# A change to a kernel

A Trainium2 kernel in raw Bass. Each change is traced through the code before it is run; then its result is given, and at the end why.

## The inputs

From the reference program:

~~~python
D_MODEL = 1024
BATCH = 1
SEQ = 256
DEPTH = 1
CTX_LEN = 256
GRID_W = 64
D_FOURIER = D_MODEL // 2
FOURIER_GROUPS = 4
FOURIER_GROUP_DIM = D_FOURIER // FOURIER_GROUPS
D_REC = D_MODEL - D_FOURIER
REC_HEADS = 4
REC_HEAD_DIM = D_REC // REC_HEADS
CHUNK = 64
SUB_CHUNK = 16
N_EXPERTS = 16
EC_CAPACITY_FACTOR = 2
D_EXPERT = 2816
NORM_EPS = 1e-6
D_IN = D_FOURIER + 5 * D_REC
N_ADA = 6
HEAD_DIM = 64
N_ATTN_HEADS = (D_MODEL // 2) // HEAD_DIM
ATTN_WIDTH = N_ATTN_HEADS * HEAD_DIM
MOBA_BLOCK = 256
MOBA_TOPK = 3
Q_CHUNK = 128
SGU_WIDTH = D_MODEL // 2
N_SGU_GROUPS = 8
SGU_GROUP_DIM = SGU_WIDTH // N_SGU_GROUPS
SGU_CHUNK = 128
D_FF = 4 * D_MODEL
N_MOD = 6
IN_WIDTH = 3 * ATTN_WIDTH + 2 * SGU_WIDTH + 2 * D_MODEL
EPS = 1e-6
_first_inputs = second_inputs
_narrow_inputs = second_inputs
DEPTH_3 = 2
N_ATT_HEADS = 8
ATT_WIDTH = N_ATT_HEADS * HEAD_DIM
N_CONV_GROUPS = 8
CONV_WIDTH = 512
MIX_WIDTH = ATT_WIDTH + CONV_WIDTH
IN_COLS = 4 * ATT_WIDTH + 4 * CONV_WIDTH
def setup_inputs(seed=0):
    out = dict(first_inputs(seed))
    for name, value in second_inputs(seed + 1).items():
        if name != "x":
            out[name + "_2"] = value
    for name, value in third_inputs(seed + 2).items():
        if name != "x":
            out[name + "_3"] = value
    return out
def setup_inputs(seed=0):
    import zlib
    import numpy as np
    out = dict(_drawn_inputs(seed))
    spreads = {}
    factors = {'ctx': 2.885,
     'c_ctx': 3.389,
     'g_mix': 4.074,
     'lb_logits': 3.625,
     'g_rec': 7.449,
     'g_ffn': 3.747,
     'b_ada_3': 8.0,
     'pre_norm_g_3': 7.95,
     'rel_bias_3': 8.0,
     'post_norm_g_3': 8.0}
    for name, (base, spread) in spreads.items():
        noise = np.random.default_rng([zlib.crc32(name.encode()), seed]).standard_normal(out[name].shape)
        drawn = base * np.exp(spread * noise) if base else spread * noise
        out[name] = jnp.asarray(drawn.astype(out[name].dtype))
    for name, factor in factors.items():
        out[name] = (out[name] * factor).astype(out[name].dtype)
    return out
~~~

## The kernel

This version passes the check below. Parts that the changes do not touch are left out, as marked.

~~~python
from contextlib import ExitStack
import numpy as np
import concourse.bass as bass
from concourse import mybir
F32 = mybir.dt.float32
F32R = mybir.dt.float32r
I32 = mybir.dt.int32
ALU = mybir.AluOpType
ACT = mybir.ActivationFunctionType
AX_X = mybir.AxisListType.X
P = 128
T = 256
NT = T // P
D = 1024
KD = D // P
# ... lines 16 to 19 left out
F_EXP = 2816
CG = 4
FJ = F_EXP // CG
FC = F_EXP // P
ATT = 8
# ... lines 25 to 27 left out
WCOL = 384
UNIT = KD * WCOL
RING = 4
HI = 4
ADA_PASS = 3072
ADA_J = ADA_PASS // CG
# ... lines 34 to 54 left out
        at, k = CCOL[name]
# ... lines 56 to 86 left out
SLOTS_ALL = 12
PAIR_AT = ((10, 11), (8, 9), (6, 7), (2, 3), (0, 1))
SINGLE_AT = (4, 5)
EXPERT = [("gate", 0, 2, 10), ("gate", 2, 2, 8), ("gate", 4, 2, 6), ("gate", 6, 2, 2),
          ("up", 0, 2, 0), ("up", 2, 1, 4), ("up", 3, 1, 5), ("up", 4, 2, 10), ("up", 6, 2, 8),
          ("down", 0, 6, 6), ("down", 6, 3, 4), ("down", 9, 6, 2), ("down", 15, 6, 0), ("down", 21, 1, 5)]
EXP_UNITS = len(EXPERT)
FIRST_CYCLE = len(PAIR_AT) + len(SINGLE_AT)
GATED = sum(w == "gate" for w, _, _, _ in EXPERT)
# ... lines 96 to 101 stand in the diff
                  [(i, THIRDS, k) for k, i in enumerate((8, 9, 10, 11, 14, 17, 20, 23))])
GATE_AT = 26
# ... lines 104 to 110 left out
PAIRS = ATT // 2
# ... lines 112 to 114 left out
class Plan:
# ... lines 116 to 119 left out
        self.last = [None] * SLOTS_ALL
        self.before = {}
        self.where = {}
        self.used = {}
        self.counts = {"unit_used": 0, "ada_used": 0}
        self.turn = 0
# ... lines 126 to 128 left out
    def unit(self, dmas=1, by="unit_used", at=None, pair=False):
        u = self.n
        self.n += 1
        if at is None:
            at = CYCLE[self.turn % RING]
            self.turn += 1
        self.where[u] = at
        both = (at, at + 1) if pair else (at,)
        self.before[u] = sorted({self.last[i] for i in both} - {None})
        for i in both:
            self.last[i] = u
        self.fill[at] += 16 * dmas
        self.ready[u] = self.fill[at]
        self.counts[by] += 1
        self.used[u] = by, self.counts[by]
        return u
# ... lines 145 to 154 left out
        self.splits.append(dict(u=u, col=col, w=w, done=done))
        return len(self.splits) - 1
    def dense(self, cols, kinds, turned=(), after=lambda i: None, flips=(), spare=(), order=None, pieces_of=None):
        pieces = []
        n = 0
        while n < cols // P:
            inside = any(a <= n < b for a, b in turned)
            end = min([cols // P] + [a for a, _ in turned if a > n])
            k = 2 if inside else min(WCOL // P, end - n)
            pieces.append((n, k, inside))
            n += k
        units = []
        for n, k, inside in [pieces[i] for i in order or range(len(pieces))]:
            first = pieces_of if not units else None
            u = self.unit(0 if first else 1)
            todo = [(n, which) for which in kinds(n)] if inside else \
                [e for i in range(n, n + k)
                 for e in [(i, which) for which in kinds(i)] + [(name, t) for m, name in flips if m == i for t in range(NT)]]
            parts = [self.split(u, i * P, k * P) for i in range(k)]
            for i, s in enumerate(parts if first else ()):
                self.splits[s]["landed"] = f"{first}{i}"
            assert not inside or parts[0] % 2 == 0
            items = [self.block(u, i == len(todo) - 1, flip=m, t=which) if isinstance(m, str) else
                     self.block(u, i == len(todo) - 1, n=m, turned=inside, src=which, col=(m - n) * P, s=parts[m - n])
                     for i, (m, which) in enumerate(todo)]
            assert "flip" not in items[-1]
            for it in items:
                it["bank"] = it["b"] % 4
                it["free"] = it["b"] - 3
            if len(units) == 1:
                for it, bank in zip(items[1:], spare):
                    it["bank"] = bank
                    it["free"] = 0
            for it in [it for it in items if "s" in it]:
                for j in range(2 if inside else 1):
                    self.splits[it["s"] + j]["done"] = it["done"]
            units.append(dict(u=u, c0=n * P, w=k * P, items=items))
            after(len(units) - 1)
        return units
def shares(units):
    n = sum(len(g["items"]) for g in units) - QKV - FIRST_HEAD - 2 * PAIRS - TAIL
    assert n % (PAIRS - 1) == 0
    return [n // (PAIRS - 1)] * (PAIRS - 1) + [0]
# ... lines 198 to 202 left out
def build(nc, inp, scratch, out):
    plan = Plan()
    ada = [[plan.unit() for _ in range(KD)]]
    ada.append(None)
    in1 = plan.dense(3072, lambda n: ["lat", "ctx"] if 8 <= n < 20 else ["lat"], [(8, 12)])
# ... lines 208 to 216 stand in the diff
        for i, (_, _, n, at) in enumerate(EXPERT):
            pair = at not in SINGLE_AT
            split_load = pair and e == 0 and i < FIRST_CYCLE
            if split_load:
# ... lines 221 to 226 stand in the diff
        u = plan.unit(2)
# ... lines 228 to 234 stand in the diff
        w = min(WCOL, D - c0)
        us = []
        for _ in range(FF // D):
            us.append(plan.unit())
        ns = range(c0 // P, (c0 + w) // P)
        at = []
        for u in us:
            at.append([])
            for n in ns:
                if u == us[-1]:
                    it = plan.block(u, n == ns[-1], n=n, col=n * P - c0)
                    at[-1].append((it, plan.split(u, n * P - c0, w, it["done"])))
                else:
                    at[-1].append((None, plan.split(u, n * P - c0, w, plan.step(u, n == ns[-1]))))
        ff2.append(dict(us=us, c0=c0, w=w, at=at, items=[it for it, _ in at[-1]]))
    in3, out3 = [], []
    for _ in range(LAYERS3):
# ... lines 252 to 256 left out
    with ctx:
        sems = {}
        def S(name):
            if name not in sems:
                sems[name] = ctx.enter_context(nc.semaphore(name))
            return sems[name]
        w_ready = [S(f"w_ready{i}") for i in range(SLOTS_ALL)]
# ... lines 264 to 276 left out
        mod = sb("mod", [P, 6, 24])
# ... lines 278 to 282 left out
        cols = sb("cols", [P, 8, KD])
        shx = sb("shx", [P, KD, 2])
        tail = sb("tail", [P, 776 + 1024])
        TMP = tail[:, 0:3 * UCOL].rearrange("p (a b) -> p a b", a=3)
# ... lines 287 to 312 left out
        def V(name, n=0, k=1):
            return vec[:, VCOL[name] + n:VCOL[name] + n + k]
# ... lines 315 to 348 left out
        SEL = ar(7 * K1, NT, EXPERTS, SLOTS)
# ... lines 350 to 371 left out
        ACC = tuple(ar((2 + i) * K1, 1024) for i in range(THIRDS))
# ... lines 373 to 375 left out
        SPACE = {0: ring_flat[:, 0:2 * UNIT], 2: ring_flat[:, 2 * UNIT:4 * UNIT], 4: w_raw[:, 0:UNIT], 5: ar(4 * K1, UNIT),
# ... lines 377 to 405 left out
        X_HI = x_parts[:, 0:2 * K1].rearrange("p (k t) -> p k t", k=KD)
        X_LO = x_parts[:, 2 * K1:4 * K1].rearrange("p (k t) -> p k t", k=KD)
# ... lines 408 to 416 left out
        S_IN2, S_FF1, S_IN3, GF2_IN2, GF2_IN3, MIX_COL = 0, 1, 2, 4, 5, 6
        def col(i, c):
            return cols[:, i, c:c + 1]
        def slot(u, *shape, of=None):
            n = 1
            for s in shape:
                n *= s
            a = SLOT[plan.where[u]][:, 0:n] if of is None else of[:, plan.where[u], 0:n]
            if len(shape) == 2:
                return a.rearrange("p (a b) -> p a b", a=shape[0])
            if len(shape) == 3:
                return a.rearrange("p (a b c) -> p a b c", a=shape[0], b=shape[1])
            return a
# ... lines 430 to 432 left out
        def _(sp):
            def used(u):
                name, n = plan.used[u]
                sp.wait_ge(S(name), n)
            def load(u, dst, src):
                for b in plan.before[u]:
                    used(b)
                sp.dma_start(dst, src).then_inc(w_ready[plan.where[u]], 16)
            def load_ada(p, which=range(KD)):
                w, h = [(inp["w_ada"][0], 0), (inp["w_ada"][0], 1), (inp["w_ada_2"][0], 0),
                        (inp["w_ada_2"][0], 1), (inp["w_ada_3"][0], 0), (inp["w_ada_3"][1], 0)][p]
                n = ADA_FIRST if p == 0 else ADA_PASS
                for kc in which:
                    u = ada[p][kc]
                    load(u, slot(u, n), w[kc * P:(kc + 1) * P, h * ADA_PASS:h * ADA_PASS + n])
            def load_dense(units, w, after=lambda i: None):
                view = w.rearrange("(k p) n -> p k n", p=P)
                for i, g in enumerate(units):
                    load(g["u"], slot(g["u"], KD, g["w"]), view[:, :, g["c0"]:g["c0"] + g["w"]])
                    after(i)
            sp.dma_start(X[:], inp["xT"]).then_inc(S("x_in"), 16)
            sp.dma_start(vec[:], inp["vec"]).then_inc(S("vec_in"), 16)
            sp.dma_start(const[:, 0:2 * P], inp["const"][:, 0:2 * P]).then_inc(S("small_in"), 16)
            sp.dma_start(CTX, inp["ctxT"]).then_inc(S("x_in"), 16)
            sp.dma_start(REL[0:33, :], inp["rel"]).then_inc(S("rel_in"), 16)
            sp.dma_start(OFFS[0:33, :], inp["offsets"]).then_inc(S("rel_in"), 16)
# ... lines 459 to 461 left out
            def thirds_until(item):
                while third_at[0] < len(THIRD_AT) and (third_at[0] < len(THIRD1) or
                                                       THIRD_AT[third_at[0] - len(THIRD1)][0] <= item):
                    n = third_at[0]
                    _, c, k = THIRD_AT[n]
                    c0 = ADA_PASS + 1024 * c if c < THIRDS else ADA_FIRST
                    if n >= len(THIRD1):
                        sp.wait_ge(S("first_used"), n - len(THIRD1) + 1)
                    sp.dma_start(THIRD1[n % len(THIRD1)], inp["w_ada"][0][k * P:(k + 1) * P, c0:c0 + 1024]).then_inc(
                        S(f"first_in{n % len(THIRD1)}"), 16)
                    third_at[0] += 1
            def after_in1(i):
                if i >= RING - 1:
                    thirds_until(used_item[i - RING + 1])
                if i == 2:
                    sp.dma_start(const[:, 2 * P:], inp["const"][:, 2 * P:]).then_inc(S("const_in"), 16)
                    sp.dma_start(WF, inp["w_fourier"][0].rearrange("g c d -> c g d")).then_inc(S("late_in"), 16)
                    sp.dma_start(WR[:], inp["w_router"][0].rearrange("(k p) e -> p k e", p=P)).then_inc(S("late_in"), 16)
# ... lines 480 to 485 left out
            load_ada(2, range(RING, KD))
            load_ada(3)
            load_dense(out1, inp["w_out"][0])
            wide = [inp[n].rearrange("a e (p k) f -> (a e) p (k f)", p=P) for n in ("w_exp_gate", "w_exp_up")]
            down = inp["w_exp_down"].rearrange("a e (p c) d -> (a e) p (c d)", p=P)
            def rows_of(e, i, first, n):
                what = EXPERT[i][0]
                if what == "down":
                    return down[e, :, first * D:(first + n) * D]
                return wide[what == "up"][e, :, first * F_EXP:(first + n) * F_EXP]
            def load_expert(e, i):
                _, first, n, at = EXPERT[i]
                w = D if EXPERT[i][0] == "down" else F_EXP
                load(exp0 + EXP_UNITS * e + i, SPACE[at][:, 0:n * w], rows_of(e, i, first, n))
            def load_half(i, h):
                _, first, _, at = EXPERT[i]
                before = [b for j, *b in halves if j == i]
                if before and before[0][h] is not None:
                    used(before[0][h])
                sp.dma_start(SPACE[at][:, UNIT * h:UNIT * h + F_EXP], rows_of(0, i, first + h, 1)).then_inc(w_ready[at], 16)
            sp.wait_ge(S("kt"), 4)
            load_half(0, 1)
            load_ada(4, range(1))
            sp.wait_ge(S("level"), LEVELS + 1)
            load_half(1, 1)
            sp.wait_ge(S("qk_ready"), LEVELS)
            sp.wait_ge(S("bias_stored"), 16 * ATT)
            load_half(2, 1)
            sp.wait_ge(S("s0"), 2)
            load_half(1, 0)
            sp.wait_ge(S("o_done"), HEADS)
            load_half(0, 0)
# ... lines 518 to 533 stand in the diff
                        load_expert(e, i)
            first = in2[0]
            for b in plan.before[first["u"]]:
                used(b)
            view = inp["w_in_2"][0].rearrange("(k p) n -> p k n", p=P)
            for it in first["items"]:
                c = it["col"]
# ... lines 541 to 553 stand in the diff
            def load_thirds(which):
                for n in which:
                    k, c = divmod(n, THIRDS)
                    if n >= len(THIRD):
                        sp.wait_ge(S("third_used"), n - len(THIRD) + 1)
                    sp.dma_start(THIRD[n % len(THIRD)], w_third[k * P:(k + 1) * P, 1024 * c:1024 * c + 1024]).then_inc(
                        S(f"third_in{n % len(THIRD)}"), 16)
            for i, g in enumerate(ff2):
                for b, u in enumerate(g["us"]):
                    load(u, slot(u, KD, g["w"]), v[b, :, :, g["c0"]:g["c0"] + g["w"]])
                    load_thirds(range(THIRDS * KD)[3 * (4 * i + b) - 6:][:3] if 4 * i + b >= 2 else ())
            for l in range(LAYERS3):
                load_dense(in3[l], inp["w_in_3"][l])
                load_dense(out3[l], inp["w_out_3"][l])
            for c in range(0, KD, 2):
                sp.wait_ge(S("x_final"), c + 2)
                sp.dma_start(out[:, c:c + 2, :], X[:, c:c + 2, :]).then_inc(S("stored"), 16)
            sp.wait_ge(S("stored"), 16 * KD // 2)
        @block.tensor
        def _(pe):
            def unit_ready(u):
                pe.wait_ge(w_ready[plan.where[u]], plan.ready[u])
            def count(ins, name):
                ins.then_inc(S(name), 1)
# ... lines 578 to 591 stand in the diff
                unit_ready(u)
                for j in range(CG):
                    m = pe.matmul(ps[32 * j:32 * j + 32, 6, :], conds[:, kc, :], slot(u, CG, 512)[:, j, :],
                                  start=(kc == 0), stop=(kc == KD - 1), skip_group_check=True)
                count(m, "unit_used")
            def first_turn():
                pe.wait_ge(S("rows_out"), 1)
                pick = ident.rearrange("p (j c) -> p j c", j=CG)[:, :, 0:4]
                for q in range(4):
                    m = pe.matmul(ps[:, 4, 16 * q:16 * q + 16], ROWS0[:, P * q:P * q + P], pick,
                                  start=True, stop=True, skip_group_check=True)
                count(m, "turned")
            def gate_sum():
                pe.wait_ge(S("brow_out"), 1)
                pe.wait_ge(S("first_used"), 1 + max(n for n, (_, c, _) in enumerate(THIRD_AT) if c == THIRDS))
# ... lines 607 to 610 left out
            def ada_sum(p, acc, by, n):
                pe.wait_ge(S("rows_out"), p)
                pe.wait_ge(S(by), n)
                for i in range(2):
                    for j in range(CG):
                        a = ADA_J * j + ADA_J // 2 * i
                        b = a + ADA_J // 2
                        while a < b:
                            c, o = divmod(a, 1024)
                            w = min(b - a, 1024 - o)
                            at = a - ADA_J * j - ADA_J // 2 * i
                            m = pe.matmul(ps[32 * j:32 * j + 32, 6 + i, at:at + w], ones[:, 0:32],
                                          acc[c][:, o:o + w], start=True, stop=True, skip_group_check=True)
                            a += w
                count(m, "ada_summed")
            def turn(p):
                pe.wait_ge(S("rows_out"), p + 1)
                if p > 0:
                    pe.wait_ge(S("mod_ready"), p)
                pick = ident.rearrange("p (j c) -> p j c", j=CG)[:, :, 0:4]
                for q in range(6):
                    m = pe.matmul(ps[:, 4, 16 * q:16 * q + 16], rows[:, q // 3, P * (q % 3):P * (q % 3) + P], pick,
                                  start=True, stop=True, skip_group_check=True)
                count(m, "turned")
            def parts(hi, lo, x_hi, x_lo):
                return (hi, x_hi), (lo, x_hi), (hi, x_lo)
            def k_outer(g, lo, src, first, ready, each, order):
# ... lines 638 to 641 left out
                for n, k in enumerate(order):
                    pe.wait_ge(S(ready), first + n + 1)
# ... lines 644 to 657 left out
            def dense_blocks(units, src, first, after=lambda i: None, ready="x_split", each=lambda k, i: None,
                             order=range(KD)):
                for gi, g in enumerate(units):
                    lo = slot(g["u"], KD, g["w"], of=ring_lo)
                    if gi == 0:
                        k_outer(g, lo, src, first, ready, each, order)
                        first = None
                        for it in g["items"]:
                            if it["last"]:
                                after(gi)
                            yield
                        continue
                    for it in g["items"]:
                        if "flip" in it:
                            flip(it, out_by(units, {"v": 11, "vs": 19}[it["flip"]]))
                            yield
                            continue
                        pe.wait_ge(S("w_split"), it["s"] + (2 if it["turned"] else 1))
                        if it["b"] >= 4:
                            pe.wait_ge(S("evacuated"), it["free"])
                        bank = it["bank"]
                        h = src(it)
                        i = it["s"] % HI
                        for t in range(NT if it["turned"] else 1):
                            for k in range(KD):
                                if it["turned"]:
                                    x = [a[:, k, P * t:P * t + P] for a in h]
                                    for j, (w, a) in enumerate(parts(w_hi[:, i:i + 2, k, :], lo[:, k, :], *x)):
                                        m = pe.matmul(ps[:, bank, 2 * P * t:2 * P * t + 2 * P], a, w,
                                                      start=(k == 0 and j == 0), stop=(k == KD - 1 and j == 2))
                                else:
                                    x = [a[:, k, :] for a in h]
                                    wl = lo[:, k, it["col"]:it["col"] + P]
                                    for j, (w, a) in enumerate(parts(w_hi[:, i, k, :], wl, *x)):
                                        m = pe.matmul(ps[:, bank, 0:a.shape[-1]], w, a, start=(k == 0 and j == 0),
                                                      stop=(k == KD - 1 and j == 2))
                        count(m, "unit_used" if it["last"] else "block_done")
# ... lines 695 to 702 stand in the diff
                inputs_split[0] += KD
                return inputs_split[0] - KD
# ... lines 705 to 762 left out
            def fill(k):
                for _ in range(k):
                    if todo:
                        p, kc = todo.pop(0)
# ... lines 767 to 797 left out
            for n in range(LEVELS):
# ... lines 799 to 802 left out
                if n < LEVELS - 1:
                    mm = 1 << n
                    for t in range(NT):
                        for h in range(HEADS):
                            for d in range(2):
                                half = 1 - d
# ... lines 809 to 812 left out
                else:
                    for h in range(HEADS):
                        for d in range(2):
                            m = pe.matmul(ps[:, base + d, P * h:P * h + P], KG[:, 4 * d + h, P * d:P * d + P],
                                          QG[:, 4 * d + h, P * (1 - d):P * (1 - d) + P], start=True, stop=True,
                                          skip_group_check=True)
# ... lines 819 to 853 left out
            ada_unit(4, 0)
            pe.wait_ge(S("o_diagonal"), 1)
# ... lines 856 to 864 stand in the diff
                for t in range(NT):
                    m = pe.matmul(ps[:, 4 + t, 0:16], H[:, k, P * t:P * t + P], WR[:, k, :],
# ... lines 867 to 871 left out
            count(m, "h_turned")
            pe.wait_ge(S("aff"), 1)
# ... lines 874 to 886 stand in the diff
                for t in range(NT):
# ... lines 888 to 894 stand in the diff
                    m = pe.transpose(ps[:, 6, P * t:P * t + P], PGRAW[:, t, :], ident)
                count(m, "gates")
# ... lines 897 to 905 left out
            def beside_first(i):
                if i == 0:
                    turn(4)
                if i == GATED:
                    pe.wait_ge(S("mod_ready"), 5)
            def expert(e, each=lambda i: None, more=True, later=1):
                pe.wait_ge(S("xcur"), e + 1)
                pe.wait_ge(S("hid_done"), e + 1)
                def landed(i):
                    pe.wait_ge(w_ready[EXPERT[i][3]], e * (16 * 2) + plan.ready[exp0 + EXP_UNITS * later + i] - later * 16 * 2)
                for i, (what, first, n, at) in enumerate(EXPERT):
                    if what == "down" and first == 0:
                        pe.wait_ge(S("hid_t"), e + 1)
                        pe.wait_ge(S("acc_done"), e + 1)
                    landed(i)
                    w = D if what == "down" else F_EXP
                    pitch = UNIT if i < FIRST_CYCLE and not later else w
                    for r in range(n):
                        k = first + r
                        if what == "down":
                            for j in range(CG):
                                a = pitch * r + T * j
                                m = pe.matmul(ps[32 * j:32 * j + 32, 4, 0:T], HIDT[:, k, :], SPACE[at][:, a:a + T],
                                              start=(k == 0), stop=(k == FC - 1), skip_group_check=True)
                            continue
                        bank = 0 if what == "gate" else 2
                        for h in range(2):
                            for j in range(CG):
                                a = pitch * r + FJ * j + FJ // 2 * h
                                m = pe.matmul(ps[32 * j:32 * j + 32, bank + h, 0:FJ // 2], XCUR[:, k, :],
                                              SPACE[at][:, a:a + FJ // 2], start=(k == 0), stop=(k == KD - 1),
                                              skip_group_check=True)
# ... lines 938 to 959 left out
            def attention(rest, units, QA, KA):
# ... lines 961 to 973 left out
                def turn_probs(h):
                    n = heads_done[0] + h
                    pe.wait_ge(S("probs"), n + 1)
                    if n >= 1:
                        pe.wait_ge(S("pt_out"), n)
# ... lines 979 to 983 left out
                def values(c):
                    n = heads_done[0] + 2 * c
                    pe.wait_ge(S("pt_out"), n + 2)
                    if c == 0:
                        pe.wait_ge(S("evacuated"), flipped_by(units, "v"))
                    if n >= 2:
                        pe.wait_ge(S("ao_out"), n // 2)
                    for kt in range(NT):
                        for i in range(2):
                            m = pe.matmul(ps[64 * i:64 * i + 64, 7, 0:T], VA[:, kt, P * c + 64 * i:P * c + 64 * i + 64],
                                          PT[:, i, T * kt:T * kt + T], start=(kt == 0), stop=(kt == 1),
                                          skip_group_check=True)
                    count(m, "ao")
                def blocks(k):
                    for _ in range(k):
# ... lines 999 to 1001 left out
                for c in range(PAIRS):
                    if c + 1 < PAIRS:
# ... lines 1004 to 1009 left out
                    blocks(shares(units)[c])
                blocks(TAIL)
# ... lines 1012 to 1017 stand in the diff
                for g in range(ATT):
                    r = 64 * (g % 2)
# ... lines 1020 to 1025 stand in the diff
                w = slot(g["u"], 2, 4, g["w"])
                for it in g["items"]:
                    pe.wait_ge(S("evacuated"), it["b"] - 3)
                    pe.wait_ge(S("sgu_read" if it["src"] == 0 else "sgo"), 1)
                    for k in range(4):
# ... lines 1031 to 1037 stand in the diff
                for b, u in enumerate(g["us"]):
                    lo = slot(u, KD, g["w"], of=ring_lo)
                    pe.wait_ge(S("ff_split"), KD * (b + 1))
                    for it, (_, s) in zip(g["items"], g["at"][b]):
# ... lines 1042 to 1044 left out
                        for k in range(KD):
                            wl = lo[:, k, it["col"]:it["col"] + P]
                            x = FF_HI[:, KD * b + k, :], FF_LO[:, KD * b + k, :]
                            for j, (w, a) in enumerate(parts(w_hi[:, s % HI, k, :], wl, *x)):
                                m = pe.matmul(ps[:, it["b"] % 4, 0:T], w, a, start=(b == 0 and k == 0 and j == 0),
# ... lines 1050 to 1058 stand in the diff
                column_sums(False)
        @block.scalar
        def _(act):
            made = {}
            def link(ins, name):
                made[name] = made.get(name, 0) + 1
                ins.then_inc(S(name), 1)
                act.wait_ge(S(name), made[name])
            def mark(ins, name):
# ... lines 1068 to 1074 stand in the diff
                mark(act.activation(rows[:, :, :], ps[:, 6:8, 0:ADA_J // 2], ACT.Copy), "rows_out")
            split_next = [0]
            def high_parts(end, group_end="end"):
                while split_next[0] < min(end, starts[group_end]):
                    s = split_next[0]
                    c = plan.splits[s]
                    if "landed" in c:
                        act.wait_ge(S(c["landed"]), 16)
                    else:
                        act.wait_ge(w_ready[plan.where[c["u"]]], plan.ready[c["u"]])
                    if s >= HI:
                        act.wait_ge(S(plan.splits[s - HI]["done"][0]), plan.splits[s - HI]["done"][1])
                    mark(act.activation(w_hi[:, s % HI, :, :], slot(c["u"], KD, c["w"])[:, :, c["col"]:c["col"] + P],
                                        ACT.Copy), "w_high")
                    split_next[0] += 1
            group = ["out1"]
# ... lines 1091 to 1099 left out
            def evacuate_scaled(it, dst, func=ACT.Identity, scale=1.0):
# ... lines 1101 to 1104 left out
                mark(act.activation(dst, TMP[:, it["b"] % 3, 0:T], func, scale=scale,
                                    bias=TMP[:, it["b"] % 3, at:at + 1]), "evacuated")
# ... lines 1107 to 1127 left out
            def modulate(dst, shift, src=XN, rooted=False, high=None):
# ... lines 1129 to 1134 left out
                for c in range(KD):
# ... lines 1136 to 1138 left out
                    else:
                        mark(act.activation(dst[:, c, :], src[:, c, :], ACT.Identity, scale=scl[:, a, c:c + 1],
                                            bias=shift[:, c:c + 1]), "modulated")
                        if high is not None:
                            mark(act.activation(high[:, c, :], src[:, c, :], ACT.Identity, scale=scl[:, a, c:c + 1],
                                                bias=shift[:, c:c + 1]), "x_high")
# ... lines 1145 to 1158 left out
            def bias_row(h):
                r = P // ATT
                act.dma_start(scratch[h:h + 1, 0:P * 512].rearrange("a (r c j) -> (a r) c j", r=r, j=512)[:, :, 0:511],
                              BROW[r * h:r * h + r, 0:511].unsqueeze(1).broadcast_to([r, ATT, 511])).then_inc(S("bias_stored"), 16)
# ... lines 1163 to 1269 left out
            act.dma_start(WS, inp["w_sgu"]).then_inc(S("sgu_in"), 16)
            act.dma_start(GS, inp["g_sgu"]).then_inc(S("sgu_in"), 16)
            act.dma_start(BS, inp["b_sgu"]).then_inc(S("sgu_in"), 16)
# ... lines 1273 to 1307 left out
            def softmax_exp(rest, units, between=lambda h: None):
                def exp(n):
                    act.wait_ge(S("row_max"), n + 1)
                    for t in range(NT):
                        mark(act.activation(SC[:, n % 2, T * t:T * t + T], SC[:, n % 2, T * t:T * t + T], ACT.Exp,
                                            bias=small[:, 48 + 2 * (n % 2) + t:49 + 2 * (n % 2) + t],
# ... lines 1314 to 1340 left out
                heads[0] += ATT
            softmax_exp(in2_out(), in2, gating_norm)
            group[0] = "end"
            for i, g in enumerate(proj2):
                for it in g["items"]:
                    evacuate(it, (SQ, XN)[it["src"]][:, it["n"], :])
                high_parts(starts["out2"] + min(2 * i + 1, 3))
            act.preload_act_table(ACT.Sqrt)
            for g in out2:
# ... lines 1350 to 1355 stand in the diff
                    evacuate_scaled(it, HFF[:, it["n"], :], ACT.Relu)
                    act.wait_ge(S("evacuated"), it["b"] + 1)
                    mark(act.activation(FF_HI[:, it["n"], :], HFF[:, it["n"], :], ACT.Square), "ff_high")
            for g in ff2:
                for b, at in enumerate(g["at"]):
                    for it, s in at:
                        high_parts(s + HI)
# ... lines 1363 to 1369 stand in the diff
                act.dma_start(BIAS[:, :, T * t:T * t + T], view[:, :, 0:T]).then_inc(S("bias_in"), 16)
            chunk_no = [0]
            for l in range(LAYERS3):
                if l > 0:
                    for c in range(KD):
                        raise_x(S_IN3 + l, c, "x_new", KD + c + 1)
                roots(l == 0, in3[l])
                def high_chunk(c):
                    if c == 3:
                        act.wait_ge(S("ao_out"), heads[0] // 2)
# ... lines 1380 to 1382 left out
                    mark(act.activation(X_HI[:, c, :], CAT3[:, c, :], ACT.Copy), "chunk_high")
# ... lines 1384 to 1417 left out
        def _(dve):
            made = {}
            def link(ins, name="dve_step"):
                made[name] = made.get(name, 0) + 1
                ins.then_inc(S(name), 1)
                dve.wait_ge(S(name), made[name])
# ... lines 1424 to 1470 left out
            def scale_columns(gain, plus_one=None, times=None):
                scales[0] += 1
                a = scl[:, scales[0] % 8, :]
                if times is not None:
                    link(tt(a, gain, times, ALU.mult), "scale_ready")
                elif plus_one is None:
# ... lines 1477 to 1479 left out
            def rms(src, gain, plus_one=None, times=None, by="modulated", then=lambda c: None):
# ... lines 1481 to 1483 left out
                before.append((by, modulations[by]))
            def final_square(c):
                waits("scaled", modulations["scaled"] - KD + c + 1)
                square(c, X)
# ... lines 1488 to 1494 stand in the diff
                    bias = bias[:, 0:k]
                v = ps[:, 4, 0:4 * k].rearrange("p (q j c) -> p j q c", q=k // CG, j=CG)
# ... lines 1497 to 1503 stand in the diff
                made[name] = made.get(name, 0) + 1
                ins.then_inc(S(name), 1)
# ... lines 1506 to 1541 left out
            def raised_scale(s_col, gain, plus_one, first=None, gain2=None):
                a = cols[:, s_col, :]
                link(stt(a, plus_one, 1.0, gain, ALU.add, ALU.mult))
                if first is not None:
                    link(tt(a, a, first, ALU.mult))
                    link(tt(cols[:, gain2, :], first, first, ALU.mult))
                    link(ts(cols[:, gain2, :], cols[:, gain2, :], 1.0 / D, None, ALU.mult))
# ... lines 1549 to 1667 left out
            for n in range(LEVELS):
# ... lines 1669 to 1674 left out
                pair = cur[:, 0:8 * nb].rearrange("p (x two) -> p x two", two=2)
# ... lines 1676 to 1742 left out
            mod_in(4)
            moe = MOE.rearrange("p (j i) t -> p j (i t)", j=CG)
# ... lines 1745 to 1753 left out
            group[0] = "out2"
            for c in range(KD):
                link(stt(X[:, c, :], MOE[:, c, :], mod[:, 1, 16 + c:17 + c], X[:, c, :], ALU.mult, ALU.add))
# ... lines 1757 to 1764 stand in the diff
            dve.transpose(HIDT, HID.rearrange("p (q c) -> p c q", c=FC)).then_inc(S("hid_t"), 1)
            waits("unit_used", pe0 + EXPERTS * EXP_UNITS - 3)
            raised_shift(mod[:, 2, 0:8])
            low_parts(starts["in2"] + 2)
            waits("scattered", EXPERTS + 1)
            for i in range(KD + 2):
                if i < KD:
                    mark(stt(X[:, i, :], ps[:, 4 + i // 2, T * (i % 2):T * (i % 2) + T], mod[:, 1, 16 + i:17 + i],
# ... lines 1773 to 1877 left out
            for g in out2:
                for it in g["items"]:
                    update(it, mod[:, 2, 16:24])
# ... lines 1881 to 1890 left out
            for g in ff1:
                for it in g["items"]:
                    scale_rows(it)
                    low_parts(it["s"] + HI)
                    if previous is not None:
# ... lines 1896 to 1901 stand in the diff
                n = next(thirds, None)
                if n is None:
                    return
                k, c = divmod(n, THIRDS)
                add_to(ACC[c], THIRD[n % len(THIRD)], k, 3, "third", n, len(THIRD), [n - THIRDS + 1])
            for g in ff2:
                for b, at in enumerate(g["at"]):
                    for it, s in at:
                        if it is None:
                            low_parts(s + HI)
                        else:
                            update(it, mod[:, 3, 16:24])
                            low_parts(s + HI)
                            raise_low(S_IN3, it["n"])
# ... lines 1916 to 1922 stand in the diff
            for l in range(LAYERS3):
                row_roots(l == 0, in3[l])
                waits("bias_in", 32)
                def taps(c):
                    w = [V("conv_w_3", 12 * l + 4 * k + c) for k in range(3)]
# ... lines 1928 to 1990 left out
        def _(pool):
            made = {}
            def link(ins, name="pool_step"):
                made[name] = made.get(name, 0) + 1
                ins.then_inc(S(name), 1)
                pool.wait_ge(S(name), made[name])
# ... lines 1997 to 2005 left out
            for n in range(LEVELS):
                m = 1 << n
                nb = T // m
                pair = cur[:, 0:8 * nb].rearrange("p (x two) -> p x two", two=2)
# ... lines 2010 to 2019 left out
            later = SEL[:, :, 1:, :]
# ... lines 2021 to 2031 left out
            pool.tensor_copy(SELCUR, later[:, :, 0, :]).then_inc(S("sel_cur"), 1)
            with pool.Fori(1, EXPERTS - 1) as e:
# ... lines 2034 to 2036 left out
                pool.tensor_copy(SELCUR, later[:, :, e, :]).then_inc(S("sel_cur"), 1)
# ... lines 2038 to 2042 left out
def kernel(**inputs):
# ... lines 2044 to 2065 left out
    inp = {n: nc.dram_tensor("in_" + n, v.shape, mybir.dt.from_np(v.dtype), kind="ExternalInput").ap()
# ... lines 2067 to 2072 left out
~~~

## The check

Each version is built for the chip and then run in the instruction-level simulator with its race detector on. The run must end, and the outputs must be finite and agree with the reference within bounds. A version can fail by a data race, a semaphore race, a deadlock, NaN or inf, wrong values, a read of memory that it has not written, or a refusal by the build. The simulator fills memory that was never written with NaN and refuses most reads of bytes that still belong to an earlier tile. The race detector takes semaphore waits and drains, with what follows from them, as order. Queue order serves between TensorE's matmuls and transposes, except in the row-tile case below; on another engine it does not order a compute instruction's write after an earlier compute instruction's read, whatever the distance. It also counts as data races, when nothing orders them, two engines on one PSUM bank and 32-partition quadrant, reads included; two matmuls from different row tiles of one tiling mode into one bank and quadrant; and two Pool instructions in which different Q7 cores both read or both write the same 16 partitions, the cores being counted from each operand's start partition. A wait on an engine's compute instruction covers its earlier compute instructions. Most reads of SBUF or PSUM bytes last written under another tensor's name are refused, padding included.

## Change 1, to the kernel above

~~~diff
--- before.py
+++ after.py
@@ -96,6 +96,9 @@
 LIFTED = sum(w != "down" for w, _, _, _ in EXPERT)
 CYCLE = (2, 3, 1, 0)
 BROW_AT = 4
+LATE = 5
+LAST = 6
+EARLY = 5
 THIRDS = ADA_PASS // 1024
 ADA_FIRST = 2048
 THIRD_AT = sorted([(3 + n, n % THIRDS, n // THIRDS) for n in range(THIRDS * KD)] +
@@ -208,9 +211,9 @@
     ada += [[plan.unit() for _ in range(KD)] for _ in range(2)]
     spare = CYCLE[(plan.turn + 3) % RING]
     ada.append([plan.unit(at=spare)])
-    out1 = plan.dense(D, lambda n: ["cat"])
+    out1 = plan.dense(D, lambda n: ["cat"], after=lambda i: ada[4].append(plan.unit(at=spare)) if i == 0 else None)
     o0, o1, o2 = [plan.where[g["u"]] for g in out1]
-    ada[4] += [plan.unit(at=s) for s in (spare, o0, o1, o2, spare, o0, o1)]
+    ada[4] += [plan.unit(at=s) for s in (o0, o1, o2)[:EARLY - 2]]
     exp0, pe0 = plan.n, plan.counts["unit_used"]
     halves = []
     for e in range(EXPERTS):
@@ -221,6 +224,7 @@
                 halves.append((i, plan.last[at], plan.last[at + 1]))
             plan.unit(2 if split_load else 1, at=at, pair=pair)
     in2 = plan.dense(4608, lambda n: ["lat"], flips=[(FLIP_AT, "v"), (21, "vs")], spare=(6, 7), pieces_of="in2_first")
+    ada[4] += [plan.unit() for _ in range(KD - EARLY - 1)]
     proj2 = []
     for c0 in range(0, D, WCOL):
         w = min(WCOL, D - c0)
@@ -228,7 +232,7 @@
         ns = range(c0 // P, (c0 + w) // P)
         proj2.append(dict(u=u, c0=c0, w=w, items=[
             plan.block(u, n == ns[-1] and s == 1, n=n, col=n * P - c0, src=s) for s in (0, 1) for n in ns]))
-    out2 = plan.dense(D, lambda n: ["merged"])
+    out2 = plan.dense(D, lambda n: ["merged"], after=lambda i: ada[4].append(plan.unit()) if i == 0 else None)
     ff1 = plan.dense(FF, lambda n: ["lat"], spare=(6, 7))
     ff2 = []
     for c0 in range(0, D, WCOL):
@@ -518,16 +522,17 @@
             load_ada(4, range(1, 2))
             sp.wait_ge(S("x_split"), 3 * KD)
             load_half(2, 0)
-            load_ada(4, range(2, 4))
+            load_ada(4, range(2, 3))
+            load_half(3, 0)
+            load_ada(4, range(3, 4))
             used(out1[-1]["u"])
+            load_ada(4, range(4, EARLY))
             load_expert(0, 5)
-            load_ada(4, range(4, KD))
+            load_half(3, 1)
+            load_half(4, 1)
             sp.wait_ge(S("h_turned"), 1)
             load_expert(0, 6)
             load_half(4, 0)
-            load_half(3, 0)
-            load_half(3, 1)
-            load_half(4, 1)
             for e in range(EXPERTS):
                 for i in range(EXP_UNITS):
                     if e > 0 or i >= FIRST_CYCLE:
@@ -541,13 +546,14 @@
                 sp.dma_start(slot(first["u"], KD, first["w"])[:, :, c:c + P],
                              view[:, :, first["c0"] + c:first["c0"] + c + P]).then_inc(S(plan.splits[it["s"]]["landed"]), 16)
             load_dense(in2[1:], inp["w_in_2"][0])
+            load_ada(4, range(EARLY, KD - 1))
             pa = inp["w_proj_attn_2"][0].rearrange("(k p) n -> p k n", p=P)
             pb = inp["w_proj_sgu_2"][0].rearrange("(k p) n -> p k n", p=P)
             for g in proj2:
                 dst = slot(g["u"], 2, 4, g["w"])
                 load(g["u"], dst[:, 0], pa[:, :, g["c0"]:g["c0"] + g["w"]])
                 load(g["u"], dst[:, 1], pb[:, :, g["c0"]:g["c0"] + g["w"]])
-            load_dense(out2, inp["w_out_2"][0])
+            load_dense(out2, inp["w_out_2"][0], lambda i: load_ada(4, range(KD - 1, KD)) if i == 0 else None)
             load_dense(ff1, inp["w_ff1_2"][0])
             v = inp["w_ff2_2"][0].rearrange("(b k p) n -> b p k n", b=FF // D, p=P)
             w_third = inp["w_ada_3"][1]
@@ -578,14 +584,15 @@
             def ada_unit(p, kc):
                 u = ada[p][kc]
                 unit_ready(u)
-                if kc == 0 and p > 0:
-                    pe.wait_ge(S("rows_out"), p)
+                first, last = (0, KD - 1) if p != 4 else (0, EARLY - 1) if kc < EARLY else (EARLY, KD - 1)
+                if kc == first and p > 0:
+                    pe.wait_ge(S("rows_out"), p if kc < EARLY else LATE)
                 for i in range(2):
                     for j in range(CG):
                         at = ADA_J * j + ADA_J // 2 * i
                         m = pe.matmul(ps[32 * j:32 * j + 32, 6 + i, 0:ADA_J // 2], conds[:, kc, :],
-                                      slot(u, ADA_PASS)[:, at:at + ADA_J // 2], start=(kc == 0),
-                                      stop=(kc == KD - 1), skip_group_check=True)
+                                      slot(u, ADA_PASS)[:, at:at + ADA_J // 2], start=(kc == first),
+                                      stop=(kc == last), skip_group_check=True)
                 count(m, "unit_used")
             def first_unit(kc):
                 u = ada[0][kc]
@@ -695,8 +702,8 @@
                         if it["last"]:
                             after(gi)
                         yield
-            def dense(units, order=range(KD)):
-                for _ in dense_blocks(units, lambda it: (X_HI, X_LO), split_input(), order=order):
+            def dense(units, order=range(KD), after=lambda i: None):
+                for _ in dense_blocks(units, lambda it: (X_HI, X_LO), split_input(), after, order=order):
                     pass
             inputs_split = [0]
             def split_input():
@@ -856,9 +863,9 @@
             for t in range(NT):
                 m = pe.matmul(ps[:, 4 + t, :], ones, ROOTS[:, HEADS * t:HEADS * t + HEADS, :], start=True, stop=True)
             count(m, "o_spread")
-            dense(out1)
+            dense(out1, after=lambda i: ada_unit(4, 1) if i == 0 else None)
             column_sums(False)
-            for kc in range(1, 4):
+            for kc in range(2, EARLY - 1):
                 ada_unit(4, kc)
             for k in range(KD):
                 pe.wait_ge(S("modulated"), k + 1)
@@ -874,13 +881,11 @@
             for t in range(NT):
                 m = pe.transpose(ps[0:16, 5, P * t:P * t + P], AFF[:, t, :], ident)
             count(m, "aff_turned")
-            for kc in range(4, 6):
-                ada_unit(4, kc)
+            ada_unit(4, EARLY - 1)
             pe.wait_ge(S("pos"), 1)
             for t in range(NT):
                 m = pe.transpose(ps[:, 5, 16 * t:16 * t + 16], POS[0:16, P * t:P * t + P], ident[0:16, 0:16])
             count(m, "pos_turned")
-            ada_unit(4, 6)
             pe.wait_ge(S("sel"), 1)
             pe.wait_ge(S("h_tok"), 4)
             for c in range(KD):
@@ -888,7 +893,6 @@
                     m = pe.matmul(ps[:, 3, SLOTS * c:SLOTS * c + SLOTS], HTOK[:, t, P * c:P * c + P], SEL[:, t, 0, :],
                                   start=(t == 0), stop=(t == NT - 1))
             count(m, "x_first")
-            ada_unit(4, 7)
             def turn_gates(e):
                 pe.wait_ge(S("pg_raw"), e + 1)
                 for t in range(NT):
@@ -1012,6 +1016,10 @@
                 assert next(rest, 0) == 0
                 heads_done[0] += ATT
             attention(rest, in2, QA2, KA2)
+            pe.wait_ge(S("pt_out"), ATT)
+            pe.wait_ge(S("ao_out"), PAIRS)
+            for kc in range(EARLY, KD - 2):
+                ada_unit(4, kc)
             pe.wait_ge(S("evacuated"), in2[-1]["items"][-1]["b"] + 1)
             pe.wait_ge(S("vsn"), 1)
             for t in range(NT):
@@ -1020,6 +1028,7 @@
                     m = pe.matmul(ps[r:r + 64, g // 2, P * t:P * t + P], VSN[:, t, 64 * g:64 * g + 64], WS[:, g, :],
                                   start=True, stop=True, skip_group_check=True)
             count(m, "sgu")
+            ada_unit(4, KD - 2)
             pe.wait_ge(S("ao_out"), heads_done[0] // 2)
             for g in proj2:
                 unit_ready(g["u"])
@@ -1031,7 +1040,8 @@
                         m = pe.matmul(ps[:, it["b"] % 4, 0:T], w[:, it["src"], k, it["col"]:it["col"] + P],
                                       (AO, SGO)[it["src"]][:, k, :], start=(k == 0), stop=(k == 3))
                     count(m, "unit_used" if it["last"] else "block_done")
-            dense(out2)
+            dense(out2, after=lambda i: ada_unit(4, KD - 1) if i == 0 else None)
+            turn(LATE)
             for _ in raised_dense(ff1, False):
                 pass
             for i, g in enumerate(ff2):
@@ -1050,9 +1060,9 @@
                                               stop=(b == FF // D - 1 and k == KD - 1 and j == 2), skip_group_check=True)
                         count(m, plan.splits[s]["done"][0])
                     if 4 * i + b == KD + 1:
-                        ada_sum(5, ACC, "third_used", THIRDS * KD)
+                        ada_sum(LAST, ACC, "third_used", THIRDS * KD)
                     if 4 * i + b == KD + 2:
-                        turn(5)
+                        turn(LAST)
             for l in range(LAYERS3):
                 attention(raised_dense(in3[l], l == 0), in3[l], QA3, KA3)
                 dense(out3[l], OUT3_ORDER)
@@ -1068,7 +1078,8 @@
                 made[name] = made.get(name, 0) + 1
                 ins.then_inc(S(name), 1)
             def rows_out(p):
-                name, n = ("ada_summed", 1 + p // 5) if p in (1, 5) else plan.used[ada[p][KD - 1]]
+                name, n = ("ada_summed", 1 + p // LAST) if p in (1, LAST) else \
+                    plan.used[ada[4][EARLY - 1 if p == 4 else KD - 1] if p >= 4 else ada[p][KD - 1]]
                 act.wait_ge(S(name), n)
                 if p > 0:
                     act.wait_ge(S("turned"), p)
@@ -1350,6 +1361,8 @@
                 for it in g["items"]:
                     high_parts(it["s"] + HI)
                     raise_x(S_FF1, it["n"], "evacuated", it["b"] + 1)
+                if g is out2[0]:
+                    rows_out(LATE)
             roots(False, ff1)
             for g in ff1:
                 for it in g["items"]:
@@ -1363,7 +1376,7 @@
                         if it is not None:
                             raise_x(S_IN3, it["n"], "evacuated", it["b"] + 1)
                     if g is ff2[-1] and b == 1:
-                        rows_out(5)
+                        rows_out(LAST)
             for t in range(NT):
                 at = T - 1 - P * t
                 view = scratch[:, at:at + P * 511].rearrange("h (q j) -> q h j", j=511)
@@ -1488,7 +1501,7 @@
             def mod_in(p):
                 waits("turned", p + 1)
                 bias = [V("b_ada", 0, 24), V("b_ada", 24, 24), V("b_ada_2", 0, 24), V("b_ada_2", 24, 24),
-                        V("b_ada_3", 0, 24), V("b_ada_3", 24, 24)][p]
+                        V("b_ada_3", 0, 24), mod[:, 4, :], V("b_ada_3", 24, 24)][p]
                 k = 24
                 if p == 0:
                     k = 16
@@ -1497,7 +1510,8 @@
                 bias = bias.rearrange("p (j q) -> p j q", j=CG)
                 if p == 0:
                     link(tt(modc[:, 0:k].rearrange("p (j q) -> p j q", j=CG), v[:, :, :, 1], bias, ALU.add))
-                link(tt(mod[:, p, 0:k].rearrange("p (j q) -> p j q", j=CG), v[:, :, :, (0, 0, 2, 2, 3, 3)[p]], bias,
+                link(tt(mod[:, (0, 1, 2, 3, 4, 4, 5)[p], 0:k].rearrange("p (j q) -> p j q", j=CG),
+                        v[:, :, :, (0, 0, 2, 2, 3, 3, 3)[p]], bias,
                         ALU.add), "mod_ready")
             x_squares = [0]
             def mark(ins, name):
@@ -1757,8 +1771,6 @@
             link(dve.memset(rs[:, T:UCOL], 1.0))
             raised_scale(S_IN2, V("g_mix_2", 0, 8), mod[:, 2, 8:16], V("g_final", 0, 8), GF2_IN2)
             raised_scale(S_FF1, V("g_ffn_2", 0, 8), mod[:, 3, 8:16])
-            raised_scale(S_IN3, V("pre_norm_g_3", 0, 8), mod[:, 4, 8:16], V("g_final_2", 0, 8), GF2_IN3)
-            link(tt(cols[:, MIX_COL, :], V("post_norm_g_3", 0, 8), mod[:, 4, 16:24], ALU.mult))
             waits("sil", EXPERTS)
             waits("unit_used", pe0 + EXPERTS * EXP_UNITS - EXP_UNITS + LIFTED)
             link(tt(HID.rearrange("p (i f) -> p i f", i=2), SIL, ps[:, 2:4, 0:FJ // 2], ALU.mult), "hid_last")
@@ -1896,6 +1908,9 @@
                         square_out(previous)
                     previous = it
             square_out(previous)
+            mod_in(LATE)
+            raised_scale(S_IN3, V("pre_norm_g_3", 0, 8), mod[:, 4, 8:16], V("g_final_2", 0, 8), GF2_IN3)
+            link(tt(cols[:, MIX_COL, :], V("post_norm_g_3", 0, 8), mod[:, 4, 16:24], ALU.mult))
             raised_shift(mod[:, 4, 0:8])
             thirds = iter(range(THIRDS * KD))
             def add_third():
@@ -1916,7 +1931,7 @@
                             add_square(it["n"], GF2_IN3)
                         add_third()
                     if g is ff2[-1] and b == 2:
-                        mod_in(5)
+                        mod_in(LAST)
                         raised_scale(S_IN3 + 1, V("pre_norm_g_3", 8, 8), mod[:, 5, 8:16])
                         link(tt(cols[:, MIX_COL + 1, :], V("post_norm_g_3", 8, 8), mod[:, 5, 16:24], ALU.mult))
             chunk_no = [0]
~~~

### Trace

1. The diff, in order.
   - Constants LATE=5, LAST=6, EARLY=5.
   - Plan: `ada[4]` now holds kc0 and kc1 at `spare`, kc2..4 at (o0,o1,o2), kc5 and kc6 after in2, and kc7 after out2[0]. This touches ring slots, `w_ready` and `unit_used`.
   - SP: `load_half(3,0)`, `load_half(3,1)` and `load_half(4,1)` move earlier. The late ada loads move behind in2 and inside out2.
   - PE: `ada_unit` gets first/last per part (banks 6, 7). `dense` gets `after`. The ada units are re-placed. `turn(LATE)` is added (bank 4), and `ada_sum` and `turn` take LAST.
   - ACT: `rows_out` is renumbered, with a new call in out2 and a moved last one.
   - DVE: `mod_in` gains a seventh entry, with `mod[:, 4, :]` as the bias of pass 5. `raised_scale(S_IN3…)` and MIX_COL move behind ff1.

2. Do PE counts of `unit_used` still follow plan order? The plan gives ada4[0], out1[0], kc1, out1[1], out1[2], kc2, kc3, kc4, experts, in2, kc5, kc6, proj2, out2[0], kc7, out2[1..]. PE runs `ada_unit(4, 0)`, then `dense(out1, after=...)`, which calls `after(gi)` at the last item of unit 0. It then runs `range(2, EARLY - 1)` = 2, 3, then kc4, the experts, in2 through attention, `range(EARLY, KD - 2)` = 5, then kc6, proj2, out2[0] and kc7. The two orders are equal.

3. Accumulation: for p=4, kc0 has start and kc4 stop; kc5 has start and kc7 stop. For kc=5 PE waits `rows_out` >= 5, which is ACT's copy for p=4. ACT's p=4 copy waits for `plan.used[ada[4][4]]`, and the p=5 copy for ada[4][7]. `ada_summed` for p=6 gives 1 + 6//6 = 2, and for p=1 gives 1. These close.

4. `turn(5)` waits `rows_out` 6 and `mod_ready` 5, and `mod_in(5)` waits `turned` 6. It adds `mod[:, 4, :]`, written by `mod_in(4)`, in place at an identical view. The index tuple (0,1,2,3,4,4,5) has seven entries and stays inside `mod`'s six rows. `raised_scale(S_IN3…)` now follows `mod_in(LATE)`, so it reads the completed sum. Closed.

5. Banks 6 and 7 for kc5: attention lies before it on PE, and the new waits `pt_out` ATT and `ao_out` PAIRS cover the readers of banks 6 and 7. The softmax bank use is partly in left-out lines, so nothing is concluded from it.

6. Slot numbers around out1 decide the moved loads. `plan.turn` runs as follows. `ada[0]` makes 8 units. in1 has 24 column blocks with turned (8,12), so its pieces start at 0, 3, 6, 8, 10, 12, 15, 18, 21, which is 9 units. `ada +=` makes 16 units. The total is 33. `spare = CYCLE[(33 + 3) % 4]` = CYCLE[0] = 2. out1 has 8 blocks in 3 units: o0 = CYCLE[1] = 3, o1 = CYCLE[2] = 1, o2 = CYCLE[3] = 0. `at=spare` does not advance the turn. Hence kc0 and kc1 are in slot 2, kc2 in slot 3, kc3 in slot 1 and kc4 in slot 0.

7. Now the halves. EXPERT[3] has at=2 (slots 2, 3), and EXPERT[4] has at=0 (slots 0, 1). `halves` records `plan.last[at], plan.last[at + 1]`: for i=3 (kc1, kc2), for i=4 (kc4, kc3). `load_half` waits for its own half's previous user but signals `w_ready[at]`, the base slot, for both halves.
   - `load_half(3,0)` writes slot 2 after kc1 is used. kc1's own wait on `w_ready[2]` was met before that, so its +16 cannot serve that wait.
   - `load_half(3,1)` waits for kc2 used, is issued after (3,0), and signals `w_ready[2]` too. No ada wait on `w_ready[2]` is outstanding. Closed.

8. Does `load_half(4,1)` close the same way? The new SP order is `load_ada(4, range(4, EARLY))`, `load_expert(0, 5)`, `load_half(3, 1)`, `load_half(4, 1)`, then `wait_ge(S("h_turned"), 1)`, `load_expert(0, 6)`, `load_half(4, 0)`. The kc4 load goes to slot 0 with +16 on `w_ready[0]`. Call the level before it R-16 and kc4's ready value R. `load_half(4,1)` waits only for kc3 used (slot 1, PE's second trip of `range(2, 4)`), then issues a DMA with +16 on the same `w_ready[0]`.

9. PE consumes kc4 later. After `aff_turned` comes `ada_unit(4, EARLY - 1)`, whose `unit_ready` waits `w_ready[0]` >= R. kc3's count precedes this wait on PE, and nothing between the two makes SP hold the half back until kc4 has been used or has landed. So two DMAs may be in flight on `w_ready[0]`: kc4 taking it from R-16 to R, and the half taking it to R+16.

10. Does issue order on SP save this? The Trainium skill's DMA page says completion is not FIFO per issuing engine. It also says that when two DMAs in flight share one semaphore, the second's early engine increments can fill the first's count, so a wait can pass before the first has fully landed. The wait for R can therefore be met by the half's +16 in place of kc4's. The other waits on this path, `h_turned`, `aff` and `modulated`, are raised by compute work and do not cover kc4's DMA.

11. In the earlier order, `load_half(4,0)` came before `load_half(4,1)`, and its `used(kc4)` put the wait on `w_ready[0]` behind PE before any half touched that semaphore. The swap removes exactly that order. With it gone, PE could also read slot 0 before kc4's bytes land, but this follows from the ambiguous wait.

12. Deadlock check of the same place: `load_half(3,1)` and `load_half(4,1)` wait for kc2 and kc3, whose loads are already issued and which PE uses before `h_turned`. `load_half(4,0)` waits for kc4, loaded earlier. No cycle shows.

13. Weighing: steps 2 to 5, 7 and 12 close on their printed lines. Step 9 does not, and it needs no particular timing, since no path orders the half's increments behind the wait for kc4. The forecast is a semaphore race on `w_ready[0]`, between the kc4 load and the second half of expert unit 4, with the unordered read of slot 0 as its consequence.

Verdict before the run: it fails with a semaphore race (chance of passing: 6 in 100).

### Result

The version failed with a semaphore race.

~~~text
SemaphoreRace: PE (I-2640) waits for semaphore $100 w_ready0 >= 160, which can be met by SP (I-214) (incremented it to 160) and also by SP (I-219) (incremented it to 176): on hardware the wait may pass after either.
~~~

## Trying a fix

Steps 8 to 11 found this fault. The message ties to them: PE I-2640 is the kc4 wait `w_ready0 >= 160`, SP I-214 the kc4 load to 160, SP I-219 `load_half(4, 1)` to 176. The half must follow PE's wait; behind `load_half(4, 0)` it inherits `used` of kc4.

~~~diff
--- before.py
+++ after.py
@@ -530,8 +530,8 @@
             load_expert(0, 5)
             load_half(3, 1)
-            load_half(4, 1)
             sp.wait_ge(S("h_turned"), 1)
             load_expert(0, 6)
             load_half(4, 0)
+            load_half(4, 1)
             for e in range(EXPERTS):
                 for i in range(EXP_UNITS):
~~~

`load_half(4, 0)` waits until PE has used kc4, so both increments of `w_ready[0]` by the halves come after the wait for 160. The total stays the same, and the expert still waits for both halves. No deadlock shows, since kc4 needs neither half. The remaining risk is a second fault in the late pass: banks 6 and 7 beside attention, or bank 4 held through ff1 until `mod_in(LATE)`, where left-out lines matter. Chance of passing: 80 in 100.

The patched version passed the check.

The run confirms that the half behind `load_half(4, 0)` cures the race, and neither feared second fault shows; it does not cover a chip, where the patched version was not run. "The half must follow PE's wait" is stricter than the rule. The race would also go if SP issued the half after a wait of its own for `w_ready[0]` to reach 160, since the half's increments would then come after those that PE's wait counts. A semaphore of its own for the half would also do, if the expert waited for it. Given up is the early issue of `load_half(4, 1)`, which again stands behind `h_turned`. The bank risks were a guess at left-out lines.

## Why change 1 failed

Rule, for increments of equal size, as two DMAs' +16, and a wait that its engine does not already know to be met: an increment that a wait for a count does not count must be ordered after that wait, or after the increments that the wait counts; if it is ordered after neither, it can meet the wait in their place. The message reports that for the wait for 160: I-214 or I-219 can meet it. A chip can be harmed too: early engine increments of the half can complete the count while some kc4 bytes are missing.

Before the change, `load_half(4, 0)` came ahead of `load_half(4, 1)`, and its `used` of slot 0's last ada unit ordered PE's wait before either half of this unit.

The trace in hindsight. The forecast was right. Steps 8 and 9 decided it. Their R-16 is 144: slot 0 loads before kc4 are 2 (`ada[0]`), 2 (in1), 4 (`ada[2]`, `ada[3]`) and 1 (out1's third unit), and 9 * 16 = 144. Step 6's slots (`spare` 2, then 3, 1, 0) and its 33 turns recount correctly, as do step 2's order and step 11's account of the old order.

One clause of step 1 is false: ACT's last `rows_out` call is not moved, since the diff only changes `rows_out(5)` to `rows_out(LAST)` in the same place; nothing rests on it. Step 5 rested partly on left-out lines and drew no conclusion on the softmax banks, so step 13 overstates it as closed on printed lines.

The patched version keeps the split ada pass and the other moved loads, which settles steps 2 to 5 for the check. It also keeps the halves of unit 3 on `w_ready[2]`, so its pass bears out step 7. Step 12's order was altered by the patch, but its waits on kc2, kc3 and kc4 remain and the run ends.

To carry over. When a DMA that signals a shared slot semaphore is issued earlier, check for every wait on that semaphore for a lower level that either the wait itself or all the increments it counts are ordered before the issue, even when the DMA writes a different slot's bytes.
